# A change to a kernel

A Trainium2 kernel in raw Bass. Each change is traced through the code before it is run; then its result is given, and at the end why.

## The inputs

From the reference program:

~~~python
D_MODEL = 1024
BATCH = 1
SEQ = 512
DEPTH = 1
CHUNK = 64
A_HEADS = D_MODEL // 128
A_HEAD_DIM = 64
A_LEFT_CHUNKS = 8
A_BAND = A_LEFT_CHUNKS + 1
A_MAX_REL = 128
B_HEADS = D_MODEL // 128
B_Q_LORA = D_MODEL // 4
B_KV_LORA = D_MODEL // 8
B_NOPE = 64
B_ROPE = 32
B_V_DIM = 64
B_QK_DIM = B_NOPE + B_ROPE
ROPE_THETA = 10000.0
Q_BLOCK = 128
A_WIDTH = A_HEADS * A_HEAD_DIM
B_WIDTH = B_HEADS * B_V_DIM
D_MIX = A_WIDTH + B_WIDTH
IN_COLS = 3 * A_WIDTH + B_Q_LORA + B_KV_LORA + B_ROPE
D_FF = ((8 * D_MODEL // 3 + 127) // 128) * 128
EPS = 1e-6
NEG_INF = -1e30
CONV_WIDTH = D_MODEL // 2
RWKV_WIDTH = D_MODEL - CONV_WIDTH
RWKV_HEAD = 64
RWKV_HEADS = RWKV_WIDTH // RWKV_HEAD
CONV_K = 31
DECAY_LORA = 64
A_LORA = 64
GATE_LORA = 160
D_FF_2 = 2816
FFN_CONV_K = 3
N_RWKV_IN = 3 * RWKV_WIDTH + DECAY_LORA + A_LORA + GATE_LORA
N_IN = 2 * CONV_WIDTH + N_RWKV_IN
RMS_EPS = 1e-6
LN_EPS = 1e-5
LNX_EPS = 64e-5
_drawn_inputs = setup_inputs
def setup_inputs(seed=0):
    out = dict(first_inputs(seed))
    for name, value in second_inputs(seed + 1).items():
        if name != "x":
            out[name + "_2"] = value
    return out
def setup_inputs(seed=0):
    import zlib
    import numpy as np
    out = dict(_drawn_inputs(seed))
    spreads = {}
    factors = {'mix_norm': 4.59,
     'a_q_norm': 8.0,
     'a_k_norm': 8.0,
     'b_q_lat_norm': 8.0,
     'b_kv_lat_norm': 7.97,
     'b_q_nope_norm': 8.0,
     'b_q_rope_norm': 8.0,
     'b_k_nope_norm': 8.0,
     'b_k_rope_norm': 8.0,
     'ffn2_norm': 2.696,
     'mix_pre_g_2': 2.737,
     'mix_post_g_2': 3.769,
     'conv_dw_b_2': 7.093,
     'conv_ln_g_2': 15.96,
     'conv_ln_b_2': 37.096,
     'w2_2': 5.873,
     'k_k_2': 39.82,
     'k_a_2': 3.992,
     'lnx_g_2': 18.68,
     'lnx_b_2': 50.85,
     'ffn_pre_g_2': 2.869,
     'ffn_post_g_2': 4.144,
     'ffn_dw_b_2': 7.506}
    for name, (base, spread) in spreads.items():
        noise = np.random.default_rng([zlib.crc32(name.encode()), seed]).standard_normal(out[name].shape)
        drawn = base * np.exp(spread * noise) if base else spread * noise
        out[name] = __import__('jax').numpy.asarray(drawn.astype(out[name].dtype))
    for name, factor in factors.items():
        out[name] = (out[name] * factor).astype(out[name].dtype)
    return out
~~~

## The kernel

This version passes the check below. Parts that the changes do not touch are left out, as marked.

~~~python
from contextlib import ExitStack
import numpy as np
import concourse.bass as bass
from concourse import mybir
P = 128
T = 512
NT = T // P
D = 1024
KD = D // P
DFF = 2816
KF = DFF // P
CH = 64
# ... lines 13 to 27 left out
def starts(items):
    at, n = {}, 0
    for name, count in items:
        at[name] = n
        n += count
    return at, n
SLAB_AT, N_SLABS = starts(SLABS)
# ... lines 35 to 71 left out
def constants():
# ... lines 73 to 90 left out
    tables = [np.ascontiguousarray(np.concatenate([np.asarray(c[k]).astype(np.float32) for k, _ in cols], 1))
              for cols in (BOTH_COLS, BLOCK1_COLS, BLOCK2_COLS)]
# ... lines 93 to 96 left out
    rope = np.stack([np.cos(ang).T[j], np.sin(ang).T[j] * sign], 1).astype(np.float32)
    return (*tables, np.ascontiguousarray(rope))
def build(nc, x_in, slabs, ada_in, vec_in, both_in, block1_in, block2_in, rope_in, relb_in, lora_in, g2b_in,
          y_out):
    ctx = ExitStack()
    with ctx:
        base = -(-nc.sbuf_base // 64) * 64
        cursor = [base]
        def place(name, cols, dt=F32, offset=None):
            if offset is None:
                offset = cursor[0]
                cursor[0] += -(-4 * cols // 32) * 32
            return nc.alloc_sbuf_tensor_at(name, [P, cols], dt, offset=offset)
# ... lines 110 to 115 left out
        tmp_t = place("tmp", 6 * T)
        vec_t, both_t = place("vec", N_VEC), place("both", N_BOTH)
# ... lines 118 to 120 left out
        mod_t, small_t = place("mod", 48 + 32), place("small", 256)
# ... lines 122 to 127 left out
        tmp = tiles(tmp_t, 6)
        act_hi, act_lo = tiles(acth_t, KF), tiles(actl_t, KF)
        def slot(name, at, n, dt=F32, w=T):
            assert at * T + n * w <= 2 * KF * T, name
            return tiles(place(name, n * w, dt, offset=arena + 4 * T * at), n, w)
        qa, ka, qn, kn = slot("qa", 0, 4), slot("ka", 4, 4), slot("qn", 8, 4), slot("kn", 12, 4)
        qr, kr, va = slot("qr", 16, 2), slot("kr", 18, 1), slot("va", 19, 4)
# ... lines 135 to 141 stand in the diff
        arena_t = place("in_arena", 2 * KF * T, offset=arena)
        in_arena = tiles(arena_t, 2 * KF)
        in_h = tiles(place("in_h", 2 * KD * T, offset=h_at), 2 * KD)
# ... lines 145 to 151 left out
        g2b, lora_act2 = g2b_t, tmp[:, 5, :]
# ... lines 153 to 155 left out
        mid_a = slot("mid_a", 0, KD)
        mid_h = tiles(place("mid_h", KD * T, offset=h_at), KD)
        bank_pair = [ctx.enter_context(nc.psum_tensor(f"banks{i}", [P, 2 * T], F32)) for i in range(4)]
        bank = [bank_pair[i // 2][:, T * (i % 2):T * (i % 2) + T] for i in range(8)]
        def vec(k, j=0, n=1):
            return vec_t[:, VEC_AT[k] + j:VEC_AT[k] + j + n]
        def const(k):
            for t, at, cols in ((both_t, BOTH_AT, BOTH_COLS), (block1_t, BLOCK1_AT, BLOCK1_COLS),
                                (block2_t, BLOCK2_AT, BLOCK2_COLS)):
                if k in at:
                    return t[:, at[k]:at[k] + dict(cols)[k]]
        ident = const("ident")
        mod = mod_t[:, 0:48]
        gs = {"mixpre": mod_t[:, 48:56], "ffnpre": mod_t[:, 56:64]}
        gp = {"mixpost": mod_t[:, 64:72], "ffnpost": mod_t[:, 72:80]}
        shf = {"mixpre": mod_t[:, 0:8], "ffnpre": mod_t[:, 24:32]}
# ... lines 172 to 177 stand in the diff
        def S(name):
            if name not in sems:
                sems[name] = ctx.enter_context(nc.semaphore(name))
            return sems[name]
# ... lines 182 to 185 left out
            return both[:, :, g, CH * c:CH * c + CH]
        def made_at(half, name, g):
            _, b, part, parts = RK_PLAN[half, name, g]
# ... lines 189 to 194 stand in the diff
            return t64.unsqueeze(1).to_broadcast([P, NC, CH])
        block = ctx.enter_context(nc.Block())
        @block.sync
        def _(sp):
            for h in range(2):
                sp.dma_start(xT[:, 4 * h:4 * h + 4, :], x_in[:, 4 * h:4 * h + 4, :]).then_inc(S(f"x_in{h}"), 16)
            for dst, src in ((both_t, both_in), (vec_t, vec_in), (block1_t, block1_in)):
                sp.dma_start(dst[:, :], src).then_inc(S("tables_in"), 16)
# ... lines 203 to 228 left out
        def _(pe):
            mm = nc.tensor.matmul
            def passes(out, hi, lo, rhs_hi, rhs_lo, start, stop):
                mm(out, hi, rhs_hi, start=start, stop=False, skip_group_check=True)
                mm(out, hi, rhs_lo, start=False, stop=False, skip_group_check=True)
                return mm(out, lo, rhs_hi, start=False, stop=stop, skip_group_check=True)
# ... lines 235 to 254 left out
            def spread(out, cols, heads):
                w = P // heads
                for t in range(NT):
                    for e in range(heads):
                        c = cols[:, heads * t + e:heads * t + e + 1].to_broadcast([P, w])
                        if heads == 1:
                            last = nc.tensor.transpose(out[:, P * t:P * t + P], c, ident)
                        else:
                            last = mm(out[w * e:w * e + w, P * t:P * t + P], c, ident, start=True, stop=True,
                                      skip_group_check=True)
                return last
            def norm_stats(name):
                q = NORMS.index(name)
                pe.wait_ge(S("norm_acc"), 6 * q + 6)
                stat(bank[7], tmp[:, 4, :], const("ones"), True, 1).then_inc(S("norm_stat"), 1)
                pe.wait_ge(S("norm_square"), 8 * q + 8)
                stat(bank[7], tmp[:, 1, :], const("ones"), False, 1).then_inc(S("norm_stat"), 1)
            def norm_spread(name):
                q = NORMS.index(name)
                pe.wait_ge(S("norm_rs"), q + 1)
                spread(bank[6], n_rs, 1).then_inc(S("norm_spread"), 1)
# ... lines 276 to 278 left out
            def gate_up(name, o, norm):
                at = SLAB_AT[name]
                def pair(i, u, wait_k=None):
                    pe.wait_ge(S("ff_product"), i * 2 + (o + u + 1))
                    for m in range(2):
                        n = 2 * u + m
                        product(bank[n], i * 4 + (at + n), (at + n) % RING, h_hi, h_lo,
# ... lines 286 to 291 left out
            def down(name, o, done, done_at, norm):
                at = SLAB_AT[name]
                for m in range(KD):
                    if m >= 4:
                        pe.wait_ge(S(done), done_at + m - 3)
                    elif name == "down3":
# ... lines 298 to 300 left out
                    for s, (k0, k1) in enumerate(DOWN_CUT):
                        n = at + 3 * m + s
# ... lines 303 to 313 left out
            def head_stat(name, bk, col, mask, width, start):
                pe.wait_ge(S("hd_square"), raw_n[0] + 1)
                stat(bank[bk][:, col:col + NT * width], tmp[:, raw_n[0] % 2, :], const(mask)[:, 0:width], start, width)\
                    .then_inc(S("hd_stat"), 1)
                raw_n[0] += 1
# ... lines 319 to 326 stand in the diff
                         ("kr0", 7, 8, "quarter", 1, False)] + \
                        [(IN1_RAW[4 + j], 5, 8 * j, "head2", 2, j == 0) for j in range(8)]
            pe.wait_ge(S("norm_std"), 2)
            for m in range(16):
                if m < 12:
                    if m >= 4:
                        pe.wait_ge(S("in1_raw"), m - 3)
                    product(bank[m % 4], at + m, (at + m) % RING, h_hi, h_lo, wait_k=after_norm("mix") if m == 0 else None)\
                        .then_inc(S("slab_done"), 1)
                else:
                    pe.wait_ge(S("w_split"), at + m + 1)
                    for k in (2 * (m - 12), 2 * (m - 12) + 1):
                        for t in range(NT):
# ... lines 340 to 345 stand in the diff
                if m == 6:
                    pe.wait_ge(S("hd_rs"), 1)
                    head_spread(hd_rs["lat"][:, 0:4], 1)
                    head_spread(hd_rs["lat"][:, 4:8], 1)
                if m == 7:
                    head_spread(hd_rs["lat"][:, 8:12], 1)
            for t in range(14):
# ... lines 353 to 365 left out
                pe.wait_ge(S("in1_raw"), 16 + t - 3)
                for k in ks:
                    w = slice(P * (first + k), P * (first + k) + P)
                    if t < 10:
                        last = passes(bank[t % 4], w_hi[:, r, w], w_lo[:, r, w], a_hi[:, k, :], a_lo[:, k, :],
                                      k == 0, k == len(ks) - 1)
# ... lines 372 to 377 stand in the diff
                        spec = (i * 8, "head2", 2)
                    elif i < 6:
                        spec = (32 + 16 * (i - 4), "head4", 4)
# ... lines 381 to 406 stand in the diff
                qs = slice(P * q, P * q + P)
                if h < 8:
                    mm(out[:, 0:L], qa[e64, j, qs], ka[e64, j, 0:L], start=True, stop=True).then_inc(S("scores"), 1)
                    return
                e32 = slice(32 * (h % 4), 32 * (h % 4) + 32)
                mm(out[:, 0:L], qn[e64, j, qs], kn[e64, j, 0:L], start=True, stop=False, skip_group_check=True)
                mm(out[:, 0:L], qr[e32, (h - 8) // 4, qs], kr[e32, 0, 0:L], start=False, stop=False,
                   skip_group_check=True, tile_position=(32 * (h % 4), 0))
                e1 = slice(32 * (h % 4), 32 * (h % 4) + 1)
                mm(out[:, L - CH:L], const("maskq")[e1, :], const("maskk")[e1, :], start=False, stop=True,
                   skip_group_check=True, tile_position=(32 * (h % 4), 0)).then_inc(S("scores"), 1)
            def turn(s):
# ... lines 419 to 421 left out
                for kt in range(s % NT + 1):
                    last = nc.tensor.transpose(bank[3 + s % 2][:, P * kt:P * kt + P], prob[:, s % 3, P * kt:P * kt + P], ident)
                last.then_inc(S("turned"), 1)
            def values(h):
                pe.wait_ge(S("probT"), NT * h + NT)
                if h % 2 == 0 and h >= 4:
                    pe.wait_ge(S("o_lo"), h // 2 - 1)
                v = va if h < 8 else vb
                for kt in range(NT):
                    last = mm(bank[5 + (h // 2) % 2][CH * (h % 2):CH * (h % 2) + CH, P * kt:T],
                              v[:, kt, CH * (h % 8):CH * (h % 8) + CH], probT[:, NT * (h % 2) + kt, P * kt:T],
                              start=kt == 0, stop=kt == NT - 1, skip_group_check=True)
                last.then_inc(S("values"), 1)
            for s in range(16 * NT + 2):
                if s < 16 * NT:
# ... lines 437 to 442 stand in the diff
            def short(name, done, done_at, wait_k, norm):
                at = SLAB_AT[name]
                for m in range(KD):
                    if m >= 4:
                        pe.wait_ge(S(done), done_at + m - 3)
                    product(bank[m % 4], at + m, (at + m) % RING, h_hi, h_lo, wait_k=wait_k if m == 0 else None)\
# ... lines 449 to 451 left out
            pe.wait_ge(S("probT"), 16 * NT)
# ... lines 453 to 457 left out
            at = SLAB_AT["in2"]
            def project(m):
                if m >= 4:
                    pe.wait_ge(S("in2_raw"), m - 3 if m <= 18 else 16 + (m - 19) // 2)
                product(bank[m % 4], at + m, (at + m) % RING, h_hi, h_lo, wait_k=after_norm("mixpre") if m == 0 else None)\
# ... lines 463 to 472 left out
            def made_in(pairs, name, g, half):
                b, _ = free_banks(name, g, half)
                for i, (lhs, rhs) in enumerate(pairs):
                    for c in range(NC):
                        for e in range(2):
                            r = const("eye64")[CH * e:CH * e + CH, :] if rhs is None else chunk(rhs, e, g, c)
                            last = mm(bank[b][CH * e:CH * e + CH, CH * c:CH * c + CH], chunk(lhs, e, g, c), r,
# ... lines 480 to 491 left out
            def lora_products(half):
                for n in range(6 * half, 6 * half + 6):
# ... lines 494 to 501 left out
                    if i < 2:
                        r = slice(CH * i, CH * i + CH)
                        mm(out[:, :], lora[r, 0, fs], lora_act[r, 0, :], start=True, stop=True).then_inc(S("lora_mm"), 1)
                    else:
                        mm(out[:, :], lora[:, 1, fs], lora_act[:, 1, :], start=True, stop=False)
                        mm(out[:, :], g2b[0:32, fs], lora_act2[0:32, :], start=False, stop=True).then_inc(S("lora_mm"), 1)
            def key_norms(half):
                for g in range(2):
# ... lines 510 to 512 left out
                    mm(bank[6 + g][:, :], const("block"), tmp[:, g, :], start=True, stop=True).then_inc(S("rk_kst"), 1)
            def bonus_sum(half, g):
                pe.wait_ge(S("rk_bz"), 2 * half + g + 1)
                pe.wait_ge(S("lora_out"), 6 * half + 6)
                mm(bank[4 + g][:, :], const("block"), mR[:, g, :], start=True, stop=True).then_inc(S("rk_bsum"), 1)
            def recurrence(half):
# ... lines 519 to 602 left out
                for g in range(2):
                    pe.wait_ge(S("rk_dsq"), 2 * half + g + 1)
                    mm(bank[6 + g][:, :], const("block"), tmp[:, g, :], start=True, stop=True).then_inc(S("rk_dst"), 1)
# ... lines 606 to 618 left out
            def made_plain(name, lhs, rhs, g, half):
                b, _ = free_banks(name, g, half)
                out = bank[b]
                mm(out[:, :], lhs, rhs[:, g, :], start=True, stop=True).then_inc(S("rk_mm"), 1)
# ... lines 623 to 627 left out
            def conv_stats():
                for j in range(4):
                    pe.wait_ge(S("conv_square"), j + 1)
                    stat(bank[7], tmp[:, j, :], const("ones"), j == 0, 1).then_inc(S("conv_stat"), 1)
            def conv_spread():
                pe.wait_ge(S("conv_rs"), 1)
                pe.wait_ge(S("conv_d"), 4)
                spread(bank[6], n_rs, 1).then_inc(S("conv_spread"), 1)
# ... lines 636 to 657 left out
            at = SLAB_AT["up"]
            def up_pair(i, u, wait_k=None):
                for m in range(2):
                    n = 2 * u + m
                    pe.wait_ge(S("taps"), i * 4 + (n + 1))
                    product(bank[n], i * 4 + (at + n), (at + n) % RING, h_hi, h_lo,
# ... lines 664 to 671 left out
        def _(act):
            f = nc.scalar.activation
            def norm_squares(name, src, wait=None):
                q = NORMS.index(name)
                for j in range(KD):
# ... lines 677 to 680 left out
                    f(tmp[:, j % 2 if j else 4, :], src[:, j, :], ACT.Square).then_inc(S("norm_square"), 1)
                act.wait_ge(S("norm_stat"), 2 * q + 2)
                f(n_std, bank[7][:, 0:4], ACT.Sqrt, bias=EPS, scale=1.0 / D).then_inc(S("norm_std"), 1)
            def norm_hi(name):
                for j in range(KD):
                    act.wait_ge(S("norm_t"), 8 * SCALED_AT[name] + j + 1)
                    if name in shf:
                        f(h_hi[:, j, :], tmp[:, 4 + j % 2, :], ACT.Identity, bias=shf[name][:, j:j + 1]).then_inc(S("norm_hi"), 1)
                    else:
                        f(h_hi[:, j, :], tmp[:, 4 + j % 2, :], ACT.Copy).then_inc(S("norm_hi"), 1)
            def gate_up(name, o):
                at = SLAB_AT[name]
                with act.Fori(0, KF // 2) as i:
                    for u in range(2):
                        act.wait_ge(S("slab_done"), i * 4 + (at + 2 * u + 2))
                        act.wait_ge(S("ff_product"), i * 2 + (o + u + 1))
                        f(tmp[:, 2 + u, :], bank[2 * u][:, :], ACT.Silu).then_inc(S("silu"), 1)
            norm_squares("ffn1", xT, lambda j: act.wait_ge(S(f"x_in{j // 4}"), 16) if j % 4 == 0 else None)
            norm_hi("ffn1")
# ... lines 700 to 706 stand in the diff
            for a in range(2):
                act.dma_start(adaw[:, a, :], ada_in[a]).then_inc(S(f"ada_in{a}"), 16)
            norm_hi("mix")
            act.wait_ge(S("c_in"), 16)
            f(silc, silc, ACT.Silu).then_inc(S("silu_c"), 1)
            def next_modulation(a):
                if a + 2 < 48:
                    act.wait_ge(S("ada_sum"), a + 1)
                    act.dma_start(adaw[:, a % 2, :], ada_in[a + 2]).then_inc(S(f"ada_in{a % 2}"), 16)
            raw = {"cq0": cq[:, 0, :], "cq1": cq[:, 1, :], "ckv0": ckv[:, 0, :], "kr0": kr[:, 0, :]}
            for j in range(4):
                raw |= {f"qa{j}": qa[:, j, :], f"ka{j}": ka[:, j, :], f"qn{j}": qn[:, j, :], f"kn{j}": kn[:, j, :]}
            raw |= {"qr0": qr[:, 0, :], "qr1": qr[:, 1, :]}
            for i, name in enumerate(IN1_RAW + LATENT_RAW):
                act.wait_ge(S("in1_raw"), i + 1 if i < 12 else i + 5)
# ... lines 722 to 728 stand in the diff
                    f(hd_rs["lat"][:, 0:4], bank[7][:, 0:4], ACT.Sqrt, bias=EPS, scale=1.0 / 256).then_inc(S("hd_std"), 1)
                    f(hd_rs["lat"][:, 4:8], bank[7][:, 4:8], ACT.Sqrt, bias=EPS, scale=1.0 / 128).then_inc(S("hd_std"), 1)
                    f(hd_rs["lat"][:, 8:12], bank[7][:, 8:12], ACT.Sqrt, bias=EPS, scale=1.0 / 32).then_inc(S("hd_std"), 1)
# ... lines 732 to 743 stand in the diff
                act.wait_ge(S("row_nmax"), s + 1)
                if s >= 3:
# ... lines 746 to 751 left out
            def keep_turned(s):
                h, q = divmod(s, NT)
# ... lines 754 to 756 left out
                n = NT * (h % 2)
# ... lines 758 to 762 left out
            for s in range(16 * NT + 2):
                if s < 16 * NT:
                    softmax(s)
                if s >= 2:
                    keep_turned(s - 2)
                    h, q = divmod(s - 2, NT)
                    if q == 3 and h < 6:
                        act.wait_ge(S("row_nmax"), NT * (h + 1))
                        act.dma_start(relb[:, h % 2, :], relb_in[h + 2]).then_inc(S(f"relb_in{h % 2}"), 16)
                    if q % 2:
                        next_modulation(16 + 2 * h + q // 2)
# ... lines 774 to 795 left out
            def move(name, dst, g, half, scale=1.0):
                act.wait_ge(S("rk_mm"), RK_PLAN[half, name, g][0])
                f(rows(dst, g), made_at(half, name, g), ACT.Copy, scale=scale).then_inc(S("rk_" + name), 1)
# ... lines 799 to 804 left out
            def lora_outs(half):
                for g in range(2):
                    G = 2 * half + g
                    for i, (dst, bias) in enumerate(((rk_w, "w0"), (rk_a, "a0"), (rk_g, None))):
                        act.wait_ge(S("lora_mm"), 3 * G + i + 1)
                        src = bank[4 + (3 * G + i) % 2][:, :]
                        if bias:
                            f(dst[:, g, :], src, ACT.Sigmoid, bias=vec(bias, G)).then_inc(S("lora_out"), 1)
                        else:
                            if half:
                                act.wait_ge(S("rk_out"), 2)
                            f(dst[:, g, :], src, ACT.Copy).then_inc(S("lora_out"), 1)
            def key_squares(half):
                for g in range(2):
                    act.wait_ge(S("rk_kk"), 2 * half + g + 1)
                    f(tmp[:, g, :], mP[:, g, :], ACT.Square).then_inc(S("rk_ksq"), 1)
# ... lines 821 to 829 left out
            def recurrence(half):
# ... lines 831 to 854 left out
                if half:
                    for j in range(4):
                        act.wait_ge(S("conv_d"), j + 1)
                        f(tmp[:, j, :], conv_out[:, j, :], ACT.Square).then_inc(S("conv_square"), 1)
# ... lines 859 to 865 left out
                for g in range(2):
                    move("d", mQ, g, half)
                    act.wait_ge(S("rk_d"), 2 * half + g + 1)
                    f(tmp[:, g, :], mQ[:, g, :], ACT.Square).then_inc(S("rk_dsq"), 1)
# ... lines 870 to 895 left out
            for j in range(4):
                act.wait_ge(S("conv_t"), j + 1)
                f(conv_out[:, j, :], conv_out[:, j, :], ACT.Silu, bias=vec("conv_ln_b", j)).then_inc(S("conv_silu"), 1)
# ... lines 899 to 901 left out
            with act.Fori(0, KF // 2) as i:
                for u in range(2):
                    act.wait_ge(S("up_product"), i * 2 + (u + 1))
                    for m in range(2):
                        n = 2 * u + m
                        act.wait_ge(S("slab_done"), i * 4 + (SLAB_AT["up"] + n + 1))
                        w2 = vec_t[:, bass.ds(i * 12 + (VEC_AT["ffn_dw_w"] + 3 * n + 2), 1)]
                        b = vec_t[:, bass.ds(i * 4 + (VEC_AT["ffn_dw_b"] + n), 1)]
                        f(tmp[:, n, :], bank[n][:, :], ACT.Identity, bias=b, scale=w2).then_inc(S("tap2"), 1)
                    act.wait_ge(S("taps"), i * 4 + (4 + 2 * u + 1))
                    f(tmp[:, 2 * u, :], tmp[:, 2 * u, :], ACT.Silu).then_inc(S("up_silu"), 1)
            norm_squares("ffnpost", mid_h, lambda j: act.wait_ge(S("mid_h"), j + 1))
        @block.vector
        def _(dve):
            v = nc.vector
            step = [0]
            def link(ins):
                step[0] += 1
                ins.then_inc(S("vector_step"), 1)
                dve.wait_ge(S("vector_step"), step[0])
            def sum_squares(name, j):
# ... lines 923 to 928 left out
                v.tensor_tensor(tmp[:, 4, :], tmp[:, 4, :], tmp[:, j % 2, :], ALU.add).then_inc(S("norm_acc"), 1)
            def norm_rs(name):
                q = NORMS.index(name)
                dve.wait_ge(S("norm_std"), q + 1)
                v.reciprocal(n_rs, n_std).then_inc(S("norm_rs"), 1)
# ... lines 934 to 961 left out
            def hidden(i, u, o, product):
                t = tmp[:, 4 + u, :]
                at = i * 2 + u
                dve.wait_ge(S(product), i * 2 + ((o if product == "ff_product" else 0) + u + 3))
                hi = acth_t[:, bass.ds(at * T, T)]
                v.tensor_copy(hi, t).then_inc(S("act_hi"), 1)
                dve.wait_ge(S("act_hi"), i * 2 + (o + u + 1))
                v.tensor_tensor(actl_t[:, bass.ds(at * T, T)], t, hi, ALU.subtract).then_inc(S("act_lo"), 1)
            def gate_up(name, o):
                with dve.Fori(0, KF // 2) as i:
                    for u in range(2):
                        dve.wait_ge(S("silu"), i * 2 + (o + u + 1))
                        dve.wait_ge(S("act_lo"), i * 2 + (o + u + 1))
                        v.tensor_tensor(tmp[:, 4 + u, :], tmp[:, 2 + u, :], bank[2 * u + 1][:, :], ALU.mult)\
                            .then_inc(S("ff_product"), 1)
                        hidden(i, u, o, "ff_product")
            def add_half(o, at, n_slabs, scale, norm):
                for m in range(KD):
                    sum_squares(norm, m - 1)
                    dve.wait_ge(S("slab_done"), at + n_slabs * (m + 1))
                    v.scalar_tensor_tensor(out=xT[:, m, :], in0=bank[m % 4][:, :], scalar=scale, in1=xT[:, m, :],
                                           op0=ALU.mult, op1=ALU.add).then_inc(S("x_new"), 1)
            for name, n in (("ff_product", 2), ("act_lo", 2), ("taps", 4), ("up_product", 2)):
                for _ in range(n):
                    v.memset(small_t[:, 255:256], 0.0).then_inc(S(name), 1)
# ... lines 987 to 989 left out
            dve.wait_ge(S("tables_in"), 48)
            norm_split("ffn1", vec("ffn1_norm", 0, 8))
# ... lines 992 to 998 stand in the diff
                else:
                    dve.wait_ge(S("ada_sum"), a)
                v.tensor_tensor_reduce(out=mod_product, in0=adaw[:, a % 2, :], in1=silc, scale=1.0, scalar=0.0,
                                       op0=ALU.mult, op1=ALU.add, accum_out=mod[:, a:a + 1]).then_inc(S("ada_sum"), 1)
            applied = [0]
# ... lines 1004 to 1010 stand in the diff
            def split_latent(src, hi, lo):
                link(v.tensor_copy(hi, src))
# ... lines 1013 to 1025 stand in the diff
                    v.reciprocal(hd_rs["lat"], hd_rs["lat"]).then_inc(S("hd_rs"), 1)
                if m == 6:
                    dve.wait_ge(S("hd_spread"), 1)
                    link(v.scalar_tensor_tensor(out=cq[:, 0, :], in0=cq[:, 0, :], scalar=vec("b_q_lat_norm", 0),
                                                in1=bank[6][:, :], op0=ALU.mult, op1=ALU.mult))
                    apply(cq[:, 1, :], vec("b_q_lat_norm", 1)).then_inc(S("hd_applied"), 1)
                    dve.wait_ge(S("hd_applied"), 1)
                    for k in range(2):
                        split_latent(cq[:, k, :], cq_hi[:, k, :], cq_lo[:, k, :])
                    apply(ckv[:, 0, :], vec("b_kv_lat_norm")).then_inc(S("hd_applied"), 1)
                    dve.wait_ge(S("hd_applied"), 2)
# ... lines 1037 to 1045 stand in the diff
            for t in range(14):
                if t in (2, 5, 13):
                    dve.wait_ge(S("slab_done"), SLAB_AT["uq"] + (2, 5, 13).index(t) + 1)
                else:
# ... lines 1050 to 1077 stand in the diff
                dve.wait_ge(S("scores"), s + 1)
                if s >= 4:
                    dve.wait_ge(S("probs"), s - 3)
                if h < 8:
# ... lines 1082 to 1085 left out
                    link(v.tensor_tensor_reduce(out=prob[:, s % 3, 0:L], in0=bank[s % 3][:, 0:L],
                                                in1=relb[:, h % 2, T - L:T], scale=1.0, scalar=LOWEST,
                                                op0=ALU.add, op1=ALU.max, accum_out=row_max[:, c:c + 1]))
                    v.tensor_scalar(row_nmax[:, c:c + 1], row_max[:, c:c + 1], -1.0, None, ALU.mult).then_inc(S("row_nmax"), 1)
# ... lines 1090 to 1092 left out
            def normalise(s):
                L, c = P * (s % NT + 1), s % 4
                dve.wait_ge(S("probs"), s + 1)
                link(v.reciprocal(row_sum[:, c:c + 1], row_sum[:, c:c + 1]))
# ... lines 1097 to 1101 left out
            for s in range(16 * NT + 3):
                if s < 16 * NT:
                    score_max(s)
                if 1 <= s <= 16 * NT:
# ... lines 1106 to 1111 stand in the diff
                        out_lo(h // 2 - 1)
            out_lo(7)
            dve.wait_ge(S("ada_sum"), 48)
            link(v.tensor_tensor(mod, mod, vec("ada_b", 0, 48), ALU.add))
            v.scalar_tensor_tensor(out=gs["mixpre"], in0=mod[:, 8:16], scalar=1.0, in1=vec("mix_pre_g", 0, 8),
                                   op0=ALU.add, op1=ALU.mult)
            v.scalar_tensor_tensor(out=gs["ffnpre"], in0=mod[:, 32:40], scalar=1.0, in1=vec("ffn_pre_g", 0, 8),
                                   op0=ALU.add, op1=ALU.mult)
            v.tensor_tensor(gp["mixpost"], mod[:, 16:24], vec("mix_post_g", 0, 8), ALU.mult)
            v.tensor_tensor(gp["ffnpost"], mod[:, 40:48], vec("ffn_post_g", 0, 8), ALU.mult).then_inc(S("mod_ready"), 1)
            add_half(8, SLAB_AT["out1"], 1, 1.0, "ffn2")
            norm_split("ffn2", vec("ffn2_norm", 0, 8))
# ... lines 1124 to 1126 left out
            for j in range(KD):
                v.scalar_tensor_tensor(out=xT[:, j, :], in0=xT[:, j, :], scalar=vec("final_norm", j), in1=bank[6][:, :],
# ... lines 1129 to 1134 left out
            link(v.tensor_scalar(omka, vec("k_a", 0, 4), -1.0, 1.0, ALU.mult, ALU.add))
            def shifted(m, dst, rows_=slice(0, P)):
                raw = shift[:, m % 2, :]
                dve.wait_ge(S("in2_raw"), m + 1)
                link(v.tensor_tensor(dst, raw[rows_, 3:515], raw[rows_, 4:516], ALU.subtract))
                v.scalar_tensor_tensor(out=dst, in0=dst, scalar=vec("mu", m)[rows_, :], in1=raw[rows_, 4:516],
                                       op0=ALU.mult, op1=ALU.add).then_inc(S("in2_shifted"), 1)
            def move(name, half, g, ins):
                dve.wait_ge(S("rk_mm"), RK_PLAN[half, name, g][0])
                ins(made_at(half, name, g)).then_inc(S("rk_" + name), 1)
            def masked(dst, src, mask, g):
                return v.tensor_tensor(rows(dst, g), src, every_chunk(const(mask)), ALU.mult)
            def shifted_half(half, i):
                shifted(3 + 6 * half + i, (rk_r, rk_k, rk_v)[i // 2][:, 2 * half + i % 2, :])
            def prepare(half, g):
# ... lines 1150 to 1152 left out
                v.tensor_scalar(mP[:, g, :], k_, vec("k_k", G), None, ALU.mult).then_inc(S("rk_kk"), 1)
# ... lines 1154 to 1171 left out
            def convolve(n):
                for k, j in taps[:n]:
                    w, src = vec("conv_w", CONV_K * j + k), conv_in[:, j, 2 + k:2 + k + T]
                    if k == 0:
                        dve.wait_ge(S("in2_raw"), 15 + j + 1)
                        v.tensor_scalar(conv_out[:, j, :], src, w, vec("conv_b", j), ALU.mult, ALU.add).then_inc(S("conv"), 1)
# ... lines 1178 to 1182 left out
            def recurrence(half):
# ... lines 1184 to 1194 left out
                for g in range(2):
# ... lines 1196 to 1198 left out
                    v.tensor_tensor(rows(mR, g), rows(mP, g), every_chunk(const("eye64")), ALU.add).then_inc(S("rk_r0"), 1)
# ... lines 1200 to 1235 left out
                if half:
                    dve.wait_ge(S("conv_std"), 1)
                    v.reciprocal(n_rs, n_std).then_inc(S("conv_rs"), 1)
# ... lines 1239 to 1303 left out
            with dve.Fori(0, KF // 2) as i:
                for u in range(2):
# ... lines 1306 to 1317 left out
                    v.tensor_tensor(tmp[:, 4 + u, :], tmp[:, 2 * u, :], tmp[:, 2 * u + 1, :], ALU.mult).then_inc(S("up_product"), 1)
# ... lines 1319 to 1329 left out
def _layout(inp):
# ... lines 1331 to 1342 left out
    kr = win[:, 1920:1952]
# ... lines 1344 to 1352 left out
    cols = [rw[:, 1536:1664], rw[:, 1664:1792], np.concatenate([rw[:, 1792:1824], zero], 1)]
# ... lines 1354 to 1387 left out
    relb = w["a_rel_bias"][:, rel]
    relb = np.where(((c >= 448) & (p < CH))[None], np.float32(-1e30), relb)
    both, block1, block2, rope = constants()
# ... lines 1391 to 1408 left out
~~~

## The check

Each version is built for the chip and then run in the instruction-level simulator with its race detector on. The run must end, and the outputs must be finite and agree with the reference within bounds. A version can fail by a data race, a semaphore race, a deadlock, NaN or inf, wrong values, a read of memory that it has not written, or a refusal by the build. The simulator fills memory that was never written with NaN and refuses most reads of bytes that still belong to an earlier tile. The race detector takes semaphore waits and drains, with what follows from them, as order. Queue order serves between TensorE's matmuls and transposes, except in the row-tile case below; on another engine it does not order a compute instruction's write after an earlier compute instruction's read, whatever the distance. It also counts as data races, when nothing orders them, two engines on one PSUM bank and 32-partition quadrant, reads included; two matmuls from different row tiles of one tiling mode into one bank and quadrant; and two Pool instructions in which different Q7 cores both read or both write the same 16 partitions, the cores being counted from each operand's start partition. A wait on an engine's compute instruction covers its earlier compute instructions. Most reads of SBUF or PSUM bytes last written under another tensor's name are refused, padding included.

## Change 1, to the kernel above

~~~diff
--- before.py
+++ after.py
@@ -135,7 +135,7 @@
         cq, ckv = slot("cq", 23, 2), slot("ckv", 25, 1)
         cq_hi, cq_lo = slot("cq_hi", 26, 2, F32R), slot("cq_lo", 28, 2, F32R)
         ckv_hi, ckv_lo = slot("ckv_hi", 30, 1, F32R), slot("ckv_lo", 31, 1, F32R)
-        rope, vb, relb = slot("rope", 32, 2), slot("vb", 34, 4), slot("relb", 38, 2)
+        rope, vb, relb = tmp[:, 0:2, :], slot("vb", 34, 4), slot("relb", 38, 2)
         adaw = slot("adaw", 40, 2, w=SLAB)
         probT = slot("probT", 23, 8)
         prob = slot("prob", 31, 3)
@@ -172,6 +172,7 @@
         n_std, n_rs = small_t[:, 0:4], small_t[:, 4:8]
         silc, mod_product = tmp_t[:, 2 * T:4 * T], tmp_t[:, 4 * T:6 * T]
         hd_rs = {"lat": small_t[:, 16:28], "main": small_t[:, 28:92], "up": small_t[:, 92:188]}
+        gain_q = small_t[:, 200:203]
         row_max, row_nmax, row_sum = small_t[:, 188:192], small_t[:, 192:196], small_t[:, 196:200]
         d_end, omka = small_t[:, 216:232], small_t[:, 232:236]
         sems = {}
@@ -189,6 +190,8 @@
             if parts == 1:
                 return bank[b].rearrange("p (c t) -> p c t", c=NC)
             return bank_pair[b // 2][:, :].rearrange("p (c n t) -> p c n t", c=NC, n=2)[:, :, part, :]
+        def spread_bank(r):
+            return 7 if r >= 11 else 6 if r % 2 == 0 else 4
         def rows(m, g=slice(None)):
             return m[:, g, :].rearrange("p (c t) -> p c t", c=NC)
         def every_chunk(t64):
@@ -319,8 +322,8 @@
             def head_spread(cols, heads):
                 r = spread_n[0]
                 if r >= 2:
-                    pe.wait_ge(S("hd_applied"), r - 1)
-                spread(bank[6 if r % 2 == 0 else 4], cols, heads).then_inc(S("hd_spread"), 1)
+                    pe.wait_ge(S("hd_applied"), r - 1 if r < 12 else r)
+                spread(bank[spread_bank(r)], cols, heads).then_inc(S("hd_spread"), 1)
                 spread_n[0] += 1
             at = SLAB_AT["in1"]
             stats_in1 = [("cq0", 7, 0, "ones", 1, True), ("cq1", 7, 0, "ones", 1, False), ("ckv0", 7, 4, "ones", 1, False),
@@ -340,6 +343,10 @@
                             if k == 0:
                                 pe.wait_ge(S("in1_raw"), 9 + t)
                             last = turned_passes(bank[t], h_hi, h_lo, k, t, (at + m) % RING, k % 2, k == 0, k == KD - 1)
+                        for j in {2: (0,), 3: (1,), 4: (2,), 5: (3,), 6: (4, 5)}.get(k, ()):
+                            if j == 0:
+                                pe.wait_ge(S("hd_rs"), 2)
+                            head_spread(hd_rs["main"][:, 8 * j:8 * j + 8], 2)
                     last.then_inc(S("slab_done"), 1)
                 if 1 <= m <= 12:
                     head_stat(*stats_in1[m - 1])
@@ -372,6 +379,8 @@
                     else:
                         last = turned_passes(bank[t % 4], a_hi, a_lo, 0, t - 10, r, 1, True, True)
                 last.then_inc(S("slab_done" if t in (2, 5, 13) else "latent_mm"), 1)
+                if t < 2:
+                    head_spread(hd_rs["main"][:, 48 + 8 * t:56 + 8 * t], 2)
                 if 1 <= t <= 10:
                     i = t - 1
                     if i < 4:
@@ -381,26 +390,26 @@
                     else:
                         spec = (64 + 8 * (i - 6), "head2", 2)
                     head_stat(LATENT_RAW[i], 7, *spec, i == 0)
-            pe.wait_ge(S("hd_rs"), 2)
-            for j in range(8):
-                head_spread(hd_rs["main"][:, 8 * j:8 * j + 8], 2)
-            pe.wait_ge(S("hd_rs"), 3)
-            for j in range(4):
-                head_spread(hd_rs["up"][:, 8 * j:8 * j + 8], 2)
-            for j in range(2):
-                head_spread(hd_rs["up"][:, 32 + 16 * j:48 + 16 * j], 4)
-            for j in range(4):
-                head_spread(hd_rs["up"][:, 64 + 8 * j:72 + 8 * j], 2)
-            for j, (m, need) in enumerate(((qr[:, 0, :], 16), (qr[:, 1, :], 17), (kr[:, 0, :], 17))):
-                pe.wait_ge(S("hd_applied"), need)
-                pe.wait_ge(S("in1_raw"), 30)
-                mm(bank[j], const("swap"), m, start=True, stop=True).then_inc(S("swapped"), 1)
+            def late_norm(j):
+                if j < 10:
+                    if j == 0:
+                        pe.wait_ge(S("hd_rs"), 3)
+                    at, heads = (8 * j, 2) if j < 4 else (32 + 16 * (j - 4), 4) if j < 6 else (64 + 8 * (j - 6), 2)
+                    head_spread(hd_rs["up"][:, at:at + NT * heads], heads)
+                    return
+                m = (qr[:, 0, :], qr[:, 1, :], kr[:, 0, :])[j - 10]
+                pe.wait_ge(S("hd_applied"), 21)
+                if j > 10:
+                    pe.wait_ge(S("roped"), j - 10)
+                mm(bank[7], const("swap"), m, start=True, stop=True).then_inc(S("swapped"), 1)
             def scores(s):
                 h, q = divmod(s, NT)
                 e, j, out = h % 2, (h % 8) // 2, bank[s % 3]
                 L, e64 = P * (q + 1), slice(CH * e, CH * e + CH)
                 if s == 0:
-                    pe.wait_ge(S("hd_applied"), 21)
+                    pe.wait_ge(S("hd_applied"), 11)
+                    pe.wait_ge(S("in1_raw"), 30)
+                if h == 8 and q == 0:
                     pe.wait_ge(S("roped"), 3)
                 if s >= 3:
                     pe.wait_ge(S("probs"), s - 2)
@@ -437,6 +446,8 @@
                     scores(s)
                 if s >= 2:
                     turn(s - 2)
+                    if s % 2 and s <= 27:
+                        late_norm((s - 3) // 2)
                     if (s - 2) % NT == 0 and s > 2:
                         values((s - 2) // NT - 1)
             values(15)
@@ -700,7 +711,6 @@
             gate_up("gu1", 0)
             norm_squares("mix", xT, lambda j: act.wait_ge(S("x_new"), j + 1))
             act.wait_ge(S("slab_done"), SLAB_AT["in1"])
-            act.dma_start(rope, rope_in).then_inc(S("rope_in"), 16)
             for h in range(2):
                 act.dma_start(relb[:, h, :], relb_in[h]).then_inc(S(f"relb_in{h}"), 16)
             act.dma_start(silc, ada_in[48]).then_inc(S("c_in"), 16)
@@ -722,7 +732,7 @@
                 if i >= 2:
                     act.wait_ge(S("hd_stat"), i - 1)
                 f(tmp[:, i % 2, :], raw[name], ACT.Square).then_inc(S("hd_square"), 1)
-                if i < 16:
+                if i < 12:
                     next_modulation(i)
                 if i == 3:
                     act.wait_ge(S("hd_stat"), 4)
@@ -732,12 +742,15 @@
                 if i == 11:
                     act.wait_ge(S("hd_stat"), 12)
                     f(hd_rs["main"], bank[5][:, 0:64], ACT.Sqrt, bias=EPS, scale=1.0 / 64).then_inc(S("hd_std"), 1)
+                    for a in range(12, 16):
+                        next_modulation(a)
                 if i == 21:
                     act.wait_ge(S("hd_stat"), 22)
                     up = hd_rs["up"]
                     f(up[:, 0:32], bank[7][:, 0:32], ACT.Sqrt, bias=EPS, scale=1.0 / 64).then_inc(S("hd_std"), 1)
                     f(up[:, 32:64], bank[7][:, 32:64], ACT.Sqrt, bias=EPS, scale=1.0 / 32).then_inc(S("hd_std"), 1)
                     f(up[:, 64:96], bank[7][:, 64:96], ACT.Sqrt, bias=EPS, scale=1.0 / 64).then_inc(S("hd_std"), 1)
+                    act.dma_start(rope, rope_in).then_inc(S("rope_in"), 16)
             def softmax(s):
                 h, q = divmod(s, NT)
                 L = P * (q + 1)
@@ -992,7 +1005,9 @@
             gate_up("gu1", 0)
             add_half(0, SLAB_AT["down1"], 3, 0.5, "mix")
             norm_split("mix", vec("mix_norm", 0, 8))
+            modulated = [0]
             def modulation(a):
+                modulated[0] = a + 1
                 dve.wait_ge(S(f"ada_in{a % 2}"), 16 * (a // 2 + 1))
                 if a == 0:
                     dve.wait_ge(S("silu_c"), 1)
@@ -1004,7 +1019,7 @@
             def apply(dst, gain, scale=None):
                 r = applied[0]
                 dve.wait_ge(S("hd_spread"), r + 1)
-                ins = v.scalar_tensor_tensor(out=dst, in0=dst, scalar=gain, in1=bank[6 if r % 2 == 0 else 4][:, :],
+                ins = v.scalar_tensor_tensor(out=dst, in0=dst, scalar=gain, in1=bank[spread_bank(r)],
                                              op0=ALU.mult, op1=ALU.mult)
                 applied[0] += 1
                 return ins
@@ -1013,13 +1028,22 @@
                 v.tensor_tensor(lo, src, hi, ALU.subtract).then_inc(S("cq_split"), 1)
             dest = [cq[:, 0, :], cq[:, 1, :], ckv[:, 0, :], kr[:, 0, :]] + [qa[:, j, :] for j in range(4)] + \
                    [ka[:, j, :] for j in range(4)] + [va[:, t, :] for t in range(NT)]
-            link(v.tensor_scalar(row_max[:, 0:1], vec("a_q_norm"), 64.0 ** -0.5, None, ALU.mult))
-            link(v.tensor_scalar(row_max[:, 1:2], vec("b_q_nope_norm"), 96.0 ** -0.5, None, ALU.mult))
-            link(v.tensor_scalar(row_max[:, 2:3], vec("b_q_rope_norm"), 96.0 ** -0.5, None, ALU.mult))
+            link(v.tensor_scalar(gain_q[:, 0:1], vec("a_q_norm"), 64.0 ** -0.5, None, ALU.mult))
+            link(v.tensor_scalar(gain_q[:, 1:2], vec("b_q_nope_norm"), 96.0 ** -0.5, None, ALU.mult))
+            link(v.tensor_scalar(gain_q[:, 2:3], vec("b_q_rope_norm"), 96.0 ** -0.5, None, ALU.mult))
             for m in range(16):
+                if m == 12:
+                    modulation(11)
+                    dve.wait_ge(S("hd_std"), 4)
+                    v.reciprocal(hd_rs["main"], hd_rs["main"]).then_inc(S("hd_rs"), 1)
+                    for j in range(4):
+                        apply(qa[:, j, :], gain_q[:, 0:1]).then_inc(S("hd_applied"), 1)
+                        modulation(12 + j)
+                    for j in range(2):
+                        apply(ka[:, j, :], vec("a_k_norm")).then_inc(S("hd_applied"), 1)
                 dve.wait_ge(S("slab_done"), SLAB_AT["in1"] + (m + 1 if m < 12 else 16))
                 v.tensor_copy(dest[m], bank[m % 4][:, :]).then_inc(S("in1_raw"), 1)
-                if 1 <= m < 13:
+                if 1 <= m < 12:
                     modulation(m - 1)
                 if m == 5:
                     dve.wait_ge(S("hd_std"), 3)
@@ -1037,9 +1061,6 @@
                     split_latent(ckv[:, 0, :], ckv_hi[:, 0, :], ckv_lo[:, 0, :])
                 if m == 8:
                     apply(kr[:, 0, :], vec("b_k_rope_norm")).then_inc(S("hd_applied"), 1)
-                if m == 14:
-                    dve.wait_ge(S("hd_std"), 4)
-                    v.reciprocal(hd_rs["main"], hd_rs["main"]).then_inc(S("hd_rs"), 1)
             raw2 = [qn[:, j, :] for j in range(4)] + [qr[:, j, :] for j in range(2)] + [kn[:, j, :] for j in range(4)] + \
                    [vb[:, t, :] for t in range(NT)]
             latent_mm = 0
@@ -1050,28 +1071,30 @@
                     latent_mm += 1
                     dve.wait_ge(S("latent_mm"), latent_mm)
                 v.tensor_copy(raw2[t], bank[t % 4][:, :]).then_inc(S("in1_raw"), 1)
-                if t < 4:
-                    modulation(12 + t)
+                if 1 <= t < 3:
+                    apply(ka[:, t + 1, :], vec("a_k_norm")).then_inc(S("hd_applied"), 1)
             dve.wait_ge(S("hd_std"), 7)
             v.reciprocal(hd_rs["up"], hd_rs["up"]).then_inc(S("hd_rs"), 1)
-            for j in range(4):
-                apply(qa[:, j, :], row_max[:, 0:1]).then_inc(S("hd_applied"), 1)
-            for j in range(4):
-                apply(ka[:, j, :], vec("a_k_norm")).then_inc(S("hd_applied"), 1)
-            for j in range(4):
-                apply(qn[:, j, :], row_max[:, 1:2]).then_inc(S("hd_applied"), 1)
-            for j in range(2):
-                apply(qr[:, j, :], row_max[:, 2:3]).then_inc(S("hd_applied"), 1)
-            for j in range(4):
-                apply(kn[:, j, :], vec("b_k_nope_norm")).then_inc(S("hd_applied"), 1)
-            dve.wait_ge(S("rope_in"), 16)
-            for j, m in enumerate((qr[:, 0, :], qr[:, 1, :], kr[:, 0, :])):
-                dve.wait_ge(S("swapped"), j + 1)
+            def late_norm(j):
+                if j < 10:
+                    if j < 4:
+                        dst, gain = qn[:, j, :], gain_q[:, 1:2]
+                    elif j < 6:
+                        dst, gain = qr[:, j - 4, :], gain_q[:, 2:3]
+                    else:
+                        dst, gain = kn[:, j - 6, :], vec("b_k_nope_norm")
+                    apply(dst, gain).then_inc(S("hd_applied"), 1)
+                    return
+                k = j - 10
+                m = (qr[:, 0, :], qr[:, 1, :], kr[:, 0, :])[k]
+                if k == 0:
+                    dve.wait_ge(S("rope_in"), 16)
+                dve.wait_ge(S("swapped"), k + 1)
                 link(v.tensor_tensor(m, m, rope[:, 0, :], ALU.mult))
-                dve.wait_ge(S("ada_sum"), 16)
-                link(v.tensor_tensor(tmp[:, 4, :], bank[j][:, :], rope[:, 1, :], ALU.mult))
+                dve.wait_ge(S("ada_sum"), modulated[0])
+                link(v.tensor_tensor(tmp[:, 4, :], bank[7], rope[:, 1, :], ALU.mult))
                 v.tensor_tensor(m, m, tmp[:, 4, :], ALU.add).then_inc(S("roped"), 1)
-                dve.wait_ge(S("roped"), j + 1)
+                dve.wait_ge(S("roped"), k + 1)
             def score_max(s):
                 h, q = divmod(s, NT)
                 L, c = P * (q + 1), s % 4
@@ -1106,6 +1129,8 @@
                     normalise(s - 1)
                     if s % 2 == 0:
                         modulation(16 + s // 2 - 1)
+                if s % 2 and 3 <= s <= 27:
+                    late_norm((s - 3) // 2)
                 if s >= 3:
                     h, q = divmod(s - 3, NT)
                     if q == 2 and h >= 2 and h % 2 == 0:
~~~

### Trace

1. Hunks in order.
- `rope` moves from arena slots 32-33 to `tmp[:, 0:2, :]`.
- `gain_q` is new, at columns 200:203 of `small_t`.
- `spread_bank(r)` gives bank 6 for even r, 4 for odd r, and 7 from r = 11.
- PE `head_spread` gets a new `hd_applied` wait and the new bank.
- PE in1 loop: six "main" spreads go into the k loop; two more go into the t loop at t = 0 and 1.
- The PE block of late spreads and swaps becomes `late_norm(j)`, called at odd s from 3 to 27. `scores(0)` waits for `hd_applied` 11 and `in1_raw` 30; s = 32 waits for `roped` 3.
- ACT: the rope DMA moves to i == 21; `next_modulation(12..15)` moves to i == 11.
- DVE: `modulated`, `apply` with the new bank, gains in `gain_q`, q/k applies at m == 12 and t = 1, 2, and `late_norm` in the attention loop.

2. Numbering of spreads. PE: r = 0, 1 at m == 6, r = 2 at m == 7, r = 3..8 for main j = 0..5, r = 9, 10 at t = 0, 1, and r = 11..20 for late j = 0..9. DVE: cq0 uses bank 6 directly and cq1 uses `apply` with r = 0 (one shared spread), ckv r = 1, kr r = 2, qa r = 3..6, ka0/ka1 r = 7, 8, ka2/ka3 r = 9, 10, late r = 11..20. The orders agree. Each apply r brings `hd_applied` to r + 1, so the total is 21. Columns agree: main 8j for qa then ka; late 8j with 2 heads, 32 + 16(j-4) with 4 heads and length `NT * heads` = 16, then 64 + 8(j-6).

3. Is a spread bank overwritten before its reader? For r = 2 to 10 the bank was last used by r - 2, whose apply gives `hd_applied` r - 1, the wait used. r = 11 waits for 10, but bank 7 last held the latent stats; `late_norm(0)` waits for `hd_rs` 3, which follows `hd_std` 7, ACT's last read of bank 7. From r = 12 the predecessor in bank 7 is r - 1, whose apply gives r, again the wait used. Closed.

4. Do the spreads disturb open groups? They run while banks 0-3 accumulate over k. Spreads write 4 and 6 only, and a start flag clears bits only in its own bank by the Trainium skill's PSUM page. Main stats sit in bank 5 and are complete before `hd_std` 4. Closed.

5. Deadlock in in1? DVE reaches m == 12 with `in1_raw` = 12. PE at m = 12 needs in1_raw 9..12, present, then runs head_stat 12, needing `hd_square` 12. ACT i = 11 does its square on in1_raw 12, then `next_modulation(11)` waits for `ada_sum` 12. DVE supplies it with `modulation(11)` before waiting for `hd_std` 4. Its ada DMA (a = 11) was issued by next_modulation(9) on ada_sum 10, from m = 10. ACT then sees hd_stat 12 and gives hd_std 4; DVE gives `hd_rs` 2.

6. Continuing: PE k = 2 spreads r = 3 (hd_applied 2), k = 3 r = 4 (needs 3, kr at m == 8), k = 4 r = 5 (needs 4, qa0), k = 5 r = 6 (5, qa1), k = 6 r = 7 (6, qa2) and r = 8 (7, qa3). DVE between them runs modulations 12..15. Slab 13 was issued on ada_sum 12, slab 14 on 13, slab 15 on 14, by ACT inside i == 11. ACT's last wait there, ada_sum 16, is met by modulation(15), which needs slab 15 only. PE finishes k = 7 and gives slab_done 16; DVE finishes ka1 with spread 9 (r = 8) already issued, then copies va. The weight-split producer is left out; PE's slab_done order is unchanged. No cycle appears.

7. The t loop. PE t = 0 waits for in1_raw 13, then r = 9 waits for hd_applied 8 (ka0). t = 1: in1_raw 14, r = 10 waits for 9 (ka1). DVE at t = 1 applies ka2, needing hd_spread 10 from PE t = 0; at t = 2 ka3, needing 11 from PE t = 1. Both are issued earlier than any PE wait that depends on them. Closed.

8. Same-engine hazards on the early applies. Does DVE read qa/ka raw with no wait on its own copies? hd_std 4 follows hd_stat 12, hd_square 12 and in1_raw 12, so copies 0..11 are covered, and so are ACT's reads of the raw tiles. For qn, qr, kn, hd_std 7 covers the copies through hd_stat 22. Closed.

9. Rope in `tmp`. In in1 and the latents the writers of tmp 0 and 1 are ACT squares; readers are PE stats. The DMA is issued after `act.wait_ge(S("hd_stat"), 22)`, which covers PE's last read and, through hd_square 22, ACT's last write. Bytes are written under the name `tmp` and read under it. DVE waits for `rope_in` 16 at k = 0. The new place matters, because `prob` covers slots 31-33 and attention now starts before the roping. silc holds tmp 2-3 and `mod_product` tmp 4-5, so no overlap. Next printed squares in tmp 0/1 come after `x_new` of ffn2, hence after `roped` 3. Some attention lines are left out; nothing printed touches tmp 0/1 there.

10. tmp 4 in roping against `mod_product`. At s = 23 the last modulation was 26 (s = 22), so `modulated[0]` = 27 and the wait is ada_sum 27, reached. The next modulation at s = 24 follows the wait on `roped` k + 1. Both directions close.

11. Start of attention. scores(0) reads qa and ka; hd_applied 11 covers ka3, the last. in1_raw 30 = 16 + 14 covers banks 0-3 and vb. turn(1) writes bank 4, last read by r = 9 (hd_applied 10). values(2) writes bank 6, last read by r = 10 (11). Bank 5 was released by hd_std 4. `prob` at slot 31 overwrites ckv_lo only after `scores`, which covers PE's earlier latent reads. Closed.

12. Late loop. PE calls at s = 3, 5, ..., 27 give j = 0..12; DVE the same. s = 3: PE issues scores(3), turn(1), spread r = 11; DVE, after score_max(3) and normalise(2), waits for hd_spread 12. s = 5: PE waits for hd_applied 12, given by DVE at s = 3. s = 21: j = 9 gives 21. s = 23: PE waits for 21, then swaps qr0 into bank 7. s = 25 waits for roped 1, s = 27 for roped 2, so bank 7 is always read first. The in-place multiply of m follows `swapped` k + 1. ACT's iteration 5 needs ada_sum 18 from DVE s = 4; generally one DVE step earlier than its own. PE values run at even s. No circular wait.

13. scores(32) reads qn, kn, qr, kr. roped 3 came at DVE s = 27, and PE itself waited for hd_applied 21 at s = 23. Closed.

14. `gain_q` is written with `link` before m = 0, read as a [P, 1] scalar. It lies between row_sum (ends 200) and d_end (216), so score_max's row_max no longer clobbers a gain. `bank[7]` without a slice is already an access pattern. Legal operands.

15. Weighing: no fault found. The riskiest new access is the rope DMA into tmp 0:2, closed by the wait on hd_stat 22 before it and rope_in 16 after it; next is bank 7 reuse, closed by `r - 1 if r < 12 else r` and the roped waits. What remains open is only use of tmp 0/1 in unprinted attention lines. The forecast is a pass.

Verdict before the run: it passes the check (chance of passing: 88 in 100).

### Result

The version passed the check.

## Why change 1 passed

A near version failed with a data race:

~~~text
RaceCondition: Single-core race (core 0)
READ(rope_78) without proper synchronization with prior op WRITE(prob_83) which is DVE instruction #368, but this READ is only synchronized with DVE instructions through #367.
Prior Instruction I-9353 : DVE TensorScalarPtr wait:S[vector_step]>=54 out=[dt.float32@prob_83_set+512:[[1536, 128], [1, 384]]] in=[dt.float32@prob_83_set+512:[[1536, 128], [1, 384]], dt.float32@small_61_set+198:[[256, 128], [1, 1]]] op0=AluOpType.mult reverse0=False op1=AluOpType.bypass reverse1=False apply_transpose=False is_tensor_scalar_addr=False is_scalar_tensor_tensor=False is_tensor_tensor_scan=False negate_second_output=False  update:S[probs_normed]++1
[cut]
~~~

From that version to this one:

~~~diff
--- before.py
+++ after.py
@@ -136,5 +136,5 @@
         cq_hi, cq_lo = slot("cq_hi", 26, 2, F32R), slot("cq_lo", 28, 2, F32R)
         ckv_hi, ckv_lo = slot("ckv_hi", 30, 1, F32R), slot("ckv_lo", 31, 1, F32R)
-        rope, vb, relb = slot("rope", 32, 2), slot("vb", 34, 4), slot("relb", 38, 2)
+        rope, vb, relb = tmp[:, 0:2, :], slot("vb", 34, 4), slot("relb", 38, 2)
         adaw = slot("adaw", 40, 2, w=SLAB)
         probT = slot("probT", 23, 8)
@@ -712,5 +712,4 @@
             norm_squares("mix", xT, lambda j: act.wait_ge(S("x_new"), j + 1))
             act.wait_ge(S("slab_done"), SLAB_AT["in1"])
-            act.dma_start(rope, rope_in).then_inc(S("rope_in"), 16)
             for h in range(2):
                 act.dma_start(relb[:, h, :], relb_in[h]).then_inc(S(f"relb_in{h}"), 16)
@@ -752,4 +751,5 @@
                     f(up[:, 32:64], bank[7][:, 32:64], ACT.Sqrt, bias=EPS, scale=1.0 / 32).then_inc(S("hd_std"), 1)
                     f(up[:, 64:96], bank[7][:, 64:96], ACT.Sqrt, bias=EPS, scale=1.0 / 64).then_inc(S("hd_std"), 1)
+                    act.dma_start(rope, rope_in).then_inc(S("rope_in"), 16)
             def softmax(s):
                 h, q = divmod(s, NT)
~~~

The rule is from the check: the race detector takes semaphore waits and drains as order, which the message finds missing here between two DVE instructions, and most reads of bytes last written under another tensor's name are refused. The easiest place to break was the rope table. Roping now starts at s = 23, inside the attention loop, while `prob = slot("prob", 31, 3)` covers slots 31 to 33.

The near version kept `slot("rope", 32, 2)`. Its message names a DVE write of `prob` at element 512, length 384, using `small` column 198. That is `prob[:, 1, :]`, slot 32, with row_sum column 2: s = 22, the `normalise` issued just before roping. The bytes are those of `rope[:, 0, :]`. Besides the unordered read, the attention probabilities had replaced the table, so an added wait alone would not have saved it.

Here `rope` is `tmp[:, 0:2, :]`, outside the arena. Its DMA follows `act.wait_ge(S("hd_stat"), 22)`, which covers the last head squares in those tiles and PE's reads of them. `dve.wait_ge(S("rope_in"), 16)` covers the load. `silc` and `mod_product` use `tmp` 2 to 5. In the kernel before change 1, roping ended before `score_max(0)` could write `prob`, so slots 32 and 33 were safe.

Bank 7 reuse is held by the wait for `hd_rs` 3 before r = 11, by the wait for `hd_applied` r from r = 12, by the wait for `hd_applied` 21 before the first swap, and by the `roped` waits before the others.

The trace in hindsight. The forecast was right. Step 9 decided it: it saw that "`prob` covers slots 31-33 and attention now starts before the roping", and closed the new place with hd_stat 22 and rope_in 16. Step 9 speaks of the "Next printed squares" after `x_new` of ffn2, and that call is not printed. Step 9 rested partly on left-out lines: the ffn2 squares call and parts of the attention code. Steps 5 and 6 left the weight-split producer unseen. The pass settles both doubts for the simulator; a chip run is not run.

To carry over. When a change moves the readers of a loaded table into a later phase, check which tiles of that phase share its slots, and that the table's new load waits for the last users of its new place.
